# A change to a kernel

A Trainium2 kernel in Tile. Each change is traced through the code before it is run; then its result is given, and at the end why.

## The inputs

From the reference program:

~~~python
D_MODEL = 1024
BATCH = 1
SEQ = 1024
DEPTH = 1
HGRN_EXPAND = 128
HGRN_WIDTH = D_MODEL
HGRN_HEADS = HGRN_WIDTH // HGRN_EXPAND
HGRN_HEAD_V = HGRN_WIDTH // HGRN_HEADS
HGRN_CHUNK = 16
POOL_WINDOWS = (2, 4, 8, 16)
POOL_GROUPS = len(POOL_WINDOWS)
POOL_WIDTH = D_MODEL
POOL_GROUP_DIM = POOL_WIDTH // POOL_GROUPS
D_FF = 4 * D_MODEL
IN_COLS = 4 * HGRN_WIDTH + POOL_WIDTH + 2 * D_MODEL
DEEPNORM_ALPHA = (2.0 * DEPTH) ** 0.25
DEEPNORM_BETA = (8.0 * DEPTH) ** -0.25
LN_EPS = 1e-5
RMS_EPS = 1e-6
kernel_name = "hgrn2_multiscale_pool_gated_hybrid_deepnorm"
_drawn_inputs = setup_inputs
def setup_inputs(seed: int = 0) -> dict:
    key = jax.random.key(seed)
    ks = jax.random.split(key, 15)
    f32 = jnp.float32
    nrm = lambda k, s: jax.random.normal(k, s, f32)
    return {
        "x": nrm(ks[0], (BATCH, SEQ, D_MODEL)),
        "w_in": nrm(ks[1], (DEPTH, D_MODEL, IN_COLS)) * D_MODEL ** -0.5,
        "lb_logits": nrm(ks[2], (DEPTH + 1, HGRN_WIDTH)) * 0.5,
        "hgrn_norm_g": 1.0 + 0.05 * nrm(ks[3], (DEPTH, HGRN_WIDTH)),
        "w_a": nrm(ks[4], (DEPTH, HGRN_WIDTH, D_MODEL)) * HGRN_WIDTH ** -0.5,
        "w_pool": nrm(ks[5], (DEPTH, POOL_GROUPS, POOL_GROUP_DIM, POOL_GROUP_DIM)) * POOL_GROUP_DIM ** -0.5,
        "pool_scale": 1.0 + 0.05 * nrm(ks[6], (DEPTH, POOL_WIDTH)),
        "w_out": nrm(ks[7], (DEPTH, D_MODEL, D_MODEL)) * (D_MODEL ** -0.5) * DEEPNORM_BETA,
        "ln1_g": 1.0 + 0.05 * nrm(ks[8], (DEPTH, D_MODEL)),
        "ln1_b": 0.02 * nrm(ks[9], (DEPTH, D_MODEL)),
        "w_up": nrm(ks[10], (DEPTH, D_MODEL, D_FF)) * D_MODEL ** -0.5,
        "w_down": nrm(ks[11], (DEPTH, D_FF, D_MODEL)) * (D_FF ** -0.5) * DEEPNORM_BETA,
        "ln2_g": 1.0 + 0.05 * nrm(ks[12], (DEPTH, D_MODEL)),
        "ln2_b": 0.02 * nrm(ks[13], (DEPTH, D_MODEL)),
    }
def setup_inputs(seed=0):
    import zlib
    import numpy as np
    out = dict(_drawn_inputs(seed))
    spreads = {}
    factors = {'lb_logits': 6.24, 'hgrn_norm_g': 8.0, 'pool_scale': 4.593, 'ln1_b': 2.727, 'ln2_b': 2.755}
    for name, (base, spread) in spreads.items():
        noise = np.random.default_rng([zlib.crc32(name.encode()), seed]).standard_normal(out[name].shape)
        drawn = base * np.exp(spread * noise) if base else spread * noise
        out[name] = __import__('jax').numpy.asarray(drawn.astype(out[name].dtype))
    for name, factor in factors.items():
        out[name] = (out[name] * factor).astype(out[name].dtype)
    return out
~~~

## The kernel

This version passes the check below.

~~~python
import math
from contextlib import ExitStack, nullcontext
import concourse.bass as bass
import concourse.tile as tile
from concourse import mybir
from concourse.masks import make_identity
from concourse._compat import with_exitstack
F32 = mybir.dt.float32
F32R = mybir.dt.float32r
U32 = mybir.dt.uint32
AF = mybir.ActivationFunctionType
ALU = mybir.AluOpType
_TC = dict(schedule_with_timeline_sim=True)
P = 128
S = 1024
D = 1024
FF = 4096
KT = D // P
HEADS = 8
HALF = 512
CH = HALF // P
SUB = 16
NB = HALF // SUB
HALO = 16
LINE = 16
NW = 10
PRIO_LAST = 3000
QUARTER = HALF // 2
PRIO = 60
WINDOWS = (2, 4, 8, 16)
ALPHA = 2.0 ** 0.25
LN_EPS = 1e-5
RMS_EPS = 1e-6
QSCALE = float(P) ** -0.5
PSUM = bass.MemoryType.PSUM
@with_exitstack
def tile_hybrid_block(
    ctx: ExitStack,
    tc: tile.TileContext,
    x: bass.AP,
    w_in: bass.AP,
    lb_logits: bass.AP,
    hgrn_norm_g: bass.AP,
    w_a: bass.AP,
    w_pool: bass.AP,
    pool_scale: bass.AP,
    w_out: bass.AP,
    ln1_g: bass.AP,
    ln1_b: bass.AP,
    w_up: bass.AP,
    w_down: bass.AP,
    ln2_g: bass.AP,
    ln2_b: bass.AP,
    out: bass.AP,
):
    nc = tc.nc
    V, A, G, PE = nc.vector, nc.scalar, nc.gpsimd, nc.tensor
    x2, out2 = x[0], out[0]
    w_in, w_a, w_out, w_up, w_down, w_pool = (
        t[0] for t in (w_in, w_a, w_out, w_up, w_down, w_pool)
    )
    const = ctx.enter_context(tc.tile_pool(name="const", bufs=1))
    pp = ctx.enter_context(tc.tile_pool(name="pp", bufs=4, space=PSUM))
    hd = ctx.enter_context(tc.tile_pool(name="hd", bufs=1, space=bass.MemoryType.DRAM))
    stat = ctx.enter_context(tc.tile_pool(name="stat", bufs=1))
    pad = ctx.enter_context(tc.tile_pool(name="pad", bufs=1, side="right"))
    G.memset(pad.tile([P, 24], F32, name="pad_top"), 0.0)
    rows_scope, w_scope = ExitStack(), ExitStack()
    act = ctx.enter_context(tc.tile_pool(name="act", bufs=28))
    seq = [0]
    def nm(s):
        seq[0] += 1
        return f"{s}_{seq[0]}"
    def act_tile():
        return act.tile([P, 2, HALF], F32R, tag="act", name=nm("act"))
    def ps_tile(tag="pj", bufs=4):
        return pp.tile([P, HALF], F32, tag=tag, name=nm("ps_" + tag), bufs=bufs)
    def f(t):
        return t.bitcast(F32)
    def mm3(ps, terms):
        n = len(terms)
        for i, (wh, wl, xh, xl) in enumerate(terms):
            PE.matmul(ps, wh, xh, start=i == 0, stop=False)
            PE.matmul(ps, wh, xl, start=False, stop=False)
            PE.matmul(ps, wl, xh, start=False, stop=i == n - 1)
    def split_act(src):
        t = act_tile()
        hi, lo = t[:, 0], t[:, 1]
        A.copy(hi, src)
        V.tensor_sub(lo, src, f(hi))
        return hi, lo
    def split(src, tile_of):
        hi, lo = tile_of(), tile_of()
        A.copy(hi, src)
        V.tensor_sub(lo, src, f(hi))
        return hi, lo
    def split_into(t, src):
        A.copy(t[:, 0], src)
        V.tensor_sub(t[:, 1], src, f(t[:, 0]))
    ident = const.tile([P, P], F32, name="ident")
    make_identity(nc, ident)
    cmask = const.tile([P, P], F32, name="cmask")
    G.memset(cmask, 1.0)
    G.affine_select(
        out=cmask, in_=cmask, compare_op=ALU.is_ge, fill=0.0, base=0,
        pattern=[[1, P]], channel_multiplier=-1,
    )
    eps_rms = const.tile([P, 1], F32, name="eps_rms")
    G.memset(eps_rms, RMS_EPS)
    eps_ln = const.tile([P, 1], F32, name="eps_ln")
    G.memset(eps_ln, LN_EPS)
    inv_n = const.tile([P, HALO], F32, name="inv_n")
    for i in range(HALO):
        G.memset(inv_n[:, i : i + 1], 1.0 / (i + 1))
    r = [None] * 8
    xp = {name: [None] * CH for name in ("a11", "a12", "a22", "s1", "s2", "s3", "s4")}
    def transposed_parts(tiles, off, name, kp, tag):
        ps = ps_tile(tag, 2)
        for c in range(CH):
            PE.transpose(ps[:, c * P : (c + 1) * P], tiles[c][:, off + kp * P : off + (kp + 1) * P], ident)
        xp[name][kp] = act_tile()
        split_into(xp[name][kp], ps)
    s3_rows = [None] * CH
    def row_sums(t):
        a11, a12 = r[t - CH][:, :HALF], r[t - CH][:, HALF:]
        a21, a22 = r[t][:, :HALF], r[t][:, HALF:]
        s1, s3 = s1_rows[t - CH], s3_rows[t - CH]
        if s3 is None:
            V.tensor_add(s1, a21, a22)
            s3_rows[t - CH] = a21
            V.tensor_sub(a21, a11, a21)
            yield
        else:
            V.tensor_sub(s3, a11, a21)
            yield
            V.tensor_add(s1, a21, a22)
        V.tensor_sub(a11, s1, a11)
        yield
        V.tensor_sub(a12, a12, a11)
        yield
    def first_tokens(*names):
        for name in names:
            for kp in range(CH):
                transposed_parts(r[:CH], HALF if name == "a12" else 0, name, kp, "tr")
    def second_tokens(name, *tags):
        where = dict(s2=(r[:CH], 0), s3=(s3_rows, 0), s1=(s1_rows, 0), a22=(r[CH:], HALF), s4=(r[:CH], HALF))
        tiles, off = where[name]
        for kp in range(CH):
            transposed_parts(tiles, off, name, kp, tags[kp % len(tags)])
    def prod(ps, w, name, first):
        wh, wl = w
        for k in range(CH):
            th, tl = xp[name][k][:, 0], xp[name][k][:, 1]
            PE.matmul(ps, wh[:, k], th, start=first and k == 0, stop=False, skip_group_check=True)
            PE.matmul(ps, wh[:, k], tl, start=False, stop=False, skip_group_check=True)
            PE.matmul(ps, wl[:, k], th, start=False, stop=k == CH - 1, skip_group_check=True)
    def raw_tile():
        return wq.tile([P, CH, 2, P], F32, tag="raw", name=nm("raw"), bufs=2)
    def w_blocks(src, c1, c2, tile_of=raw_tile):
        raw = tile_of(), tile_of()
        def load(*which):
            for kh in range(2):
                rows_of = src[kh * HALF : (kh + 1) * HALF, :].rearrange("(k p) c -> p k c", p=P)
                if c2 == c1 + P and len(which) == 2:
                    done = nc.sync.dma_start(
                        out=raw[kh].rearrange("p k n c -> p k (n c)"), in_=rows_of[:, :, c1 : c1 + 2 * P]
                    )
                else:
                    for n in which:
                        c = (c1, c2)[n]
                        done = nc.sync.dma_start(out=raw[kh][:, :, n], in_=rows_of[:, :, c : c + P])
            return done
        return raw, load
    def loaded_blocks(*args):
        raw, load = w_blocks(*args)
        load(0, 1)
        return raw
    def w_tile():
        return wq.tile([P, CH, P], F32R, tag="w", name=nm("w"), bufs=NW)
    def w_part(src):
        return split(src, w_tile)
    def w_diff(a, b):
        t = wq.tile([P, CH, P], F32, tag="t", name=nm("t"), bufs=2)
        V.tensor_sub(t, a, b)
        return t
    n_c = [0]
    def c_wide():
        n_c[0] += 1
        pool, n = (wq, 2) if n_c[0] % 3 == 0 else (ca, 4)
        return pool.tile([P, HALF + 2 * HALO], F32, tag="c", name=nm("c"), bufs=n)[:, : HALO + HALF]
    spare = []
    def c_tile():
        return spare.pop() if spare else c_wide()[:, HALO:]
    def pair(raw, rooms, takes, pz_tag="pj", twin=False):
        b11, b12, b21, b22 = (raw[kh][:, :, n] for kh in range(2) for n in range(2))
        c, ps = {}, {}
        def copied(room, ps):
            t = room()
            A.copy(t, ps)
            return t
        def added(t, ps):
            V.tensor_add(t, t, ps)
            return t
        def t3():
            c["t"] = w_diff(b22, b12)
            return w_part(c["t"])
        def t2():
            V.tensor_add(c["t"], c["t"], b11)
            return w_part(c["t"])
        def t4():
            V.tensor_sub(c["t"], b21, c["t"])
            return w_part(c["t"])
        def t1():
            return w_part(w_diff(b12, b11))
        def p1(w):
            ps["a"] = ps_tile()
            prod(ps["a"], w, "a11", True)
            c[11] = copied(rooms[0], ps["a"])
        def p2(w):
            ps["c"] = ps_tile()
            prod(ps["c"], w, "a12", True)
        def p7(w):
            ps["z"] = ps_tile(pz_tag, 4 if pz_tag == "pj" else 2)
            prod(ps["z"], w, "s3", True)
            with tc.high_priority(PRIO):
                takes[0](added(c[11], ps["c"]))
                c[22] = copied(rooms[2], ps["z"])
        def p6(w):
            prod(ps["a"], w, "s2", False)
            with tc.high_priority(PRIO):
                c[21] = copied(rooms[1], ps["a"])
        def p4(w):
            prod(ps["z"], w, "a22", False)
            with tc.high_priority(PRIO):
                takes[2](added(c[21], ps["z"]))
        def p5(w):
            prod(ps["a"], w, "s1", False)
            with tc.high_priority(PRIO):
                takes[3](added(c[22], ps["a"]))
        def p3(w):
            prod(ps["a"], w, "s4", False)
            with tc.high_priority(PRIO):
                takes[1](ps["a"])
        def t0():
            return w_part(b11)
        def b_21():
            return w_part(b21)
        def b_22():
            return w_part(b22)
        return (
            ((t0,), ((t0, p1),)),
            ((b_21,), ((b_21, p2),)),
            *((((t3,), ((t3, p7),)), ((t2,), ((t2, p6),))) if twin else (((t3, t2), ((t2, p6), (t3, p7))),)),
            ((t4, t1) if twin else (t1, t4), ((t1, p5), (t4, p4))),
            ((b_22,), ((b_22, p3),)),
        )
    def run(*pairs, made=()):
        for i, steps in enumerate(zip(*pairs)):
            made_now = list(made[i]) if made else []
            if made_now:
                made_now.pop(0)()
            ws = [{operand: operand() for operand in operands} for operands, _ in steps]
            for n in range(len(ws[0])):
                if made_now:
                    made_now.pop(0)()
                for w, (_, products) in zip(ws, steps):
                    operand, product = products[n]
                    product(w[operand])
    def run_second(pairs, sums):
        def later(name, *tags, summed=False):
            def made():
                if summed:
                    for one in sums:
                        next(one)
                second_tokens(name, *tags)
            return made
        made = (
            (later("s3", "tr", "hg", summed=True), later("s2", "tr", summed=True)), (later("s1", "tr"),),
            (later("a22", "tr"), later("s4", "tr", summed=True)), (),
        )
        run(*(p[2:] for p in pairs), made=made)
    ca = ctx.enter_context(tc.tile_pool(name="ca", bufs=4, reuse_waits="tile"))
    s1_rows = [None] * CH
    wq = w_scope.enter_context(tc.tile_pool(name="wq", bufs=1, side="right", reuse_waits="tile"))
    with tc.tile_pool(name="xr", bufs=8, side="right", reuse_waits="tile") as xr:
        prm_r = xr.tile([32, P], F32, tag="prm", name="prm_r", bufs=1)
        nc.scalar.dma_start(out=prm_r[0:16, :], in_=lb_logits.rearrange("l (j p) -> (l j) p", p=P))
        nc.scalar.dma_start(out=prm_r[16:24, :], in_=hgrn_norm_g[0].rearrange("(j p) -> j p", p=P))
        nc.scalar.dma_start(out=prm_r[24:32, :], in_=pool_scale[0].rearrange("(j p) -> j p", p=P))
        prm = const.tile([P, 32], F32, name="prm")
        ps = ps_tile("tr", 2)
        PE.transpose(ps[:, 0:32], prm_r, ident[0:32, 0:32])
        V.tensor_copy(prm, ps[:, 0:32])
        g_col, pscale = prm[:, 16:24], prm[:, 24:32]
        lb = const.tile([P, 8], F32, name="lb")
        one_lb = const.tile([P, 8], F32, name="one_lb")
        e01 = const.tile([P, 16], F32, name="e01")
        V.tensor_max(lb, prm[:, 0:8], prm[:, 8:16])
        V.tensor_sub(e01[:, 0:8], prm[:, 0:8], lb)
        V.tensor_sub(e01[:, 8:16], prm[:, 8:16], lb)
        A.activation(e01, e01, AF.Exp)
        V.tensor_add(lb, e01[:, 0:8], e01[:, 8:16])
        V.reciprocal(lb, lb)
        V.tensor_mul(lb, lb, e01[:, 0:8])
        V.tensor_scalar(one_lb, lb, -1.0, 1.0, ALU.mult, ALU.add)
        for t in range(8):
            r[t] = xr.tile([P, D], F32, tag="xr", name=nm("xr"))
        s1_rows[:] = [xr.tile([P, HALF], F32, tag="s1", name=nm("s1"), bufs=CH) for _ in range(CH)]
        def load_x(t, i):
            w = slice(i * HALF, (i + 1) * HALF)
            nc.sync.dma_start(out=r[t][:, w], in_=x2[t * P : (t + 1) * P, w])
        blocks = [
            w_blocks(w_in, 0, D),
            w_blocks(w_in, 2 * D, 3 * D, lambda: xr.tile([P, CH, 2, P], F32, tag="raw", name=nm("raw"), bufs=2)),
        ]
        given = [[None] * 4 for _ in range(2)]
        def keep(n, i):
            def take(src):
                given[n][i] = src
            return take
        pairs = [
            pair(raw, (c_tile,) * 3, [keep(n, i) for i in range(4)], "hg", True) for n, (raw, _) in enumerate(blocks)
        ]
        for i in range(2):
            for t in range(CH):
                load_x(t, i)
            blocks[i][1](0)
        for t in range(CH, 8):
            for i in range(2):
                load_x(t, i)
        for _, load in blocks:
            load(1)
        for i, name in enumerate(("a11", "a12")):
            first_tokens(name)
            run(*(p[i : i + 1] for p in pairs))
        s3_rows[:] = [c_tile() for _ in range(CH)]
        run_second(pairs, [row_sums(t) for t in range(CH, 8)])
    def dram(name, width=HALF):
        return hd.tile([P, width], F32, tag=name, name=name)
    od = [[dram(f"o{h}_{u}") for u in range(2)] for h in range(HEADS)]
    gad = [[dram(f"ga{j}_{u}") for u in range(2)] for j in range(8)]
    gbd = [[dram(f"gb{j}_{u}") for u in range(2)] for j in range(8)]
    pod = [[dram(f"po{j}_{u}") for u in range(2)] for j in range(8)]
    pbd = [[dram(f"pb{j}_{u}") for u in range(2)] for j in range(8)]
    osd = {name: [dram(f"{name}_{kp}") for kp in range(CH)] for name in ("s1", "s2", "s3", "s4")}
    merged = [[None] * KT for _ in range(2)]
    def raw_rows(src, k2, cc):
        raw = raw_tile().rearrange("p k n c -> p (k n c)").rearrange("p (k c) -> p k c", c=HALF)
        rows_of = src[k2 * P : (k2 + 2) * P, cc * HALF : (cc + 1) * HALF].rearrange("(k p) c -> p k c", p=P)
        nc.sync.dma_start(out=raw, in_=rows_of)
        return raw
    def row_tile():
        return w_tile().rearrange("p k c -> p (k c)")
    def loaded(src, tile_of):
        t = tile_of()
        nc.sync.dma_start(out=t, in_=src)
        return t
    def o_operand(name):
        where = dict(a11=lambda kp: od[kp][0], a12=lambda kp: od[kp + CH][0], a22=lambda kp: od[kp + CH][1])
        for kp in range(CH):
            src = where[name](kp) if name in where else osd[name][kp]
            xp[name][kp] = act_tile()
            split_into(xp[name][kp], loaded(src, c_tile))
    def o_sums(kp, tile_of=c_tile):
        a11, a21, a12, a22 = (loaded(od[k][u], tile_of) for k, u in ((kp, 0), (kp, 1), (kp + CH, 0), (kp + CH, 1)))
        V.tensor_add(a22, a21, a22)
        V.tensor_sub(a21, a11, a21)
        V.tensor_sub(a11, a22, a11)
        V.tensor_sub(a12, a12, a11)
        for name, t in zip(("s3", "s2", "s1", "s4"), (a21, a11, a22, a12)):
            nc.sync.dma_start(out=osd[name][kp], in_=t)
    with tc.tile_pool(name="tmp", bufs=1, side="right", reuse_waits="tile") as tmp:
        starts = tmp.tile([P, NB // 2, SUB], F32, name="starts")
        G.memset(starts, 0.0)
        G.memset(starts[:, :, 0:1], 1.0)
        att = [tmp.tile([P, CH, P], F32, name=f"att{i}") for i in range(1)]
        for t in att:
            G.memset(t, 0.0)
        def tt(tag, bufs=1):
            return tmp.tile([P, HALF], F32, tag=tag, name=nm(tag), bufs=bufs)
        def small(tag, shape, bufs=2):
            n = math.prod(shape[1:])
            t = tmp.tile([P, max(n, LINE)], F32, tag=tag, name=nm(tag), bufs=bufs)[:, :n]
            return t if len(shape) == 2 else t.rearrange("p (a b) -> p a b", b=shape[2])
        def head_inputs(h):
            fs, qs, og, vs = ([None, None] for _ in range(4))
            def room(ring, tag):
                ring[1] = tt(tag, 3)
                return ring[1]
            def take_f(u):
                def take(src):
                    t = fs[u] = fs[u] or tt("f", 3)
                    A.activation(t, src, AF.Sigmoid)
                    A.activation(t, t, AF.Identity, bias=lb[:, h : h + 1], scale=one_lb[:, h : h + 1])
                return take
            def take_q(u):
                def take(src):
                    t = qs[u] = tt("q", 3)
                    A.activation(t, src, AF.Sigmoid)
                    V.scalar_tensor_tensor(t, src, QSCALE, t, ALU.mult, ALU.mult)
                return take
            def take_og(u):
                def take(src):
                    t = og[u] = og[u] or tt("og", 3)
                    A.activation(t, src, AF.Sigmoid)
                return take
            def take_v(u):
                def take(src):
                    ps = ps_tile("tr", 2)
                    for c in range(CH):
                        PE.transpose(ps[:, c * P : (c + 1) * P], src[:, c * P : (c + 1) * P], ident)
                    vs[u] = tmp.tile([P, CH, P], F32, tag="v", name=nm("v"), bufs=3)
                    A.copy(vs[u].rearrange("p c d -> p (c d)"), ps)
                return take
            takes = (take_q(0), take_f(0), take_q(1), take_f(1)), (take_v(0), take_og(0), take_v(1), take_og(1))
            if h == 0:
                for ts, srcs in zip(takes, given):
                    for i in (0, 2, 3, 1):
                        ts[i](srcs[i])
            else:
                run(pair(loaded_blocks(w_in, h * P, D + h * P), (c_tile, c_tile, lambda: room(fs, "f")), takes[0]))
                raw = loaded_blocks(w_in, 2 * D + h * P, 3 * D + h * P)
                run(pair(raw, (c_tile, c_tile, lambda: room(og, "og")), takes[1]))
            return fs, qs, og, vs
        def gates(j):
            spare = j == KT - 1
            rooms = [lambda tag=tag: tt(tag, 3) for tag in ("q", "f", "og")] if spare else (c_tile,) * 3
            def take(dst, src=None):
                def put(t):
                    s = (tt("v", 3) if spare else c_tile()) if src else t
                    A.activation(s, t, AF.Sigmoid)
                    nc.sync.dma_start(out=dst, in_=s)
                return put
            run(pair(
                loaded_blocks(w_in, 5 * D + j * P, 6 * D + j * P), rooms,
                (take(gad[j][0]), take(gbd[j][0], True), take(gad[j][1]), take(gbd[j][1])),
            ))
        def pool_products(g):
            tags = iter(("q", "f", "og", "v") * 3)
            def room():
                return tt(next(tags), 3)
            raw = raw_tile().rearrange("p k n c -> p (k n c)")[:, : 2 * 2 * P].rearrange("p (k c) -> p k c", c=2 * P)
            nc.sync.dma_start(out=raw, in_=w_pool[g].rearrange("(k p) c -> p k c", p=P))
            wh, wl = split(raw, lambda: w_tile().rearrange("p k c -> p (k c)").rearrange("p (k c) -> p k c", c=2 * P))
            for u in range(2):
                pl = [split(loaded(pod[2 * g + i][u], room), row_tile) for i in range(2)]
                for i in range(2):
                    w = slice(i * P, (i + 1) * P)
                    j = 2 * g + i
                    t = loaded(gbd[j][u], room)
                    ps = ps_tile("hg", 2)
                    mm3(ps, [(wh[:, c, w], wl[:, c, w], *pl[c]) for c in range(2)])
                    V.scalar_tensor_tensor(t, ps, pscale[:, j : j + 1], t, ALU.mult, ALU.mult)
                    nc.sync.dma_start(out=pbd[j][u], in_=t)
        def pooled(g):
            j, win = 2 * g, WINDOWS[g]
            def mean(c, u):
                for lo in (QUARTER, 0):
                    pv = c[:, lo : lo + HALO + QUARTER]
                    cur = pv
                    for lev in range(g + 1):
                        s = 1 << lev
                        nx = small("pA" if lev % 2 == 0 else "pC", [P, HALO + QUARTER + HALO], 1)[:, : HALO + QUARTER]
                        V.tensor_add(nx[:, 2 * s - 1 :], cur[:, 2 * s - 1 :], cur[:, s - 1 : HALO + QUARTER - s])
                        cur = nx
                    n = HALO
                    if u == 0 and lo == 0:
                        n += win - 1
                        V.tensor_mul(cur[:, HALO:n], cur[:, HALO:n], inv_n[:, : win - 1])
                        V.tensor_sub(pv[:, HALO:n], cur[:, HALO:n], pv[:, HALO:n])
                    V.scalar_tensor_tensor(pv[:, n:], cur[:, n:], 1.0 / win, pv[:, n:], ALU.mult, ALU.subtract)
            def put(c, i, u):
                nc.sync.dma_start(out=pod[j + i][u], in_=c[:, HALO:])
            wide = [[None, None], [None, None]]
            before = small("bef", [P, HALO])
            def room(i, u):
                wide[i][u] = c_wide()
                return wide[i][u][:, HALO:]
            def first(c, i):
                G.memset(c[:, :HALO], 0.0)
                mean(c, 0)
                put(c, i, 0)
            def second(c, i):
                mean(c, 1)
                put(c, i, 1)
            def take_11(_):
                c = wide[0][0]
                A.copy(before, c[:, HALF:])
                first(c, 0)
            def take_21(_):
                c = wide[0][1]
                A.copy(c[:, :HALO], before)
                second(c, 0)
            def take_12(ps):
                c, c22 = c_wide(), wide[1][1]
                A.copy(c[:, HALO:], ps)
                A.copy(c22[:, :HALO], c[:, HALF:])
                first(c, 1)
                second(c22, 1)
            run(pair(
                loaded_blocks(w_in, 4 * D + j * P, 4 * D + (j + 1) * P),
                (lambda: room(0, 0), lambda: room(0, 1), lambda: room(1, 1)), (take_11, take_12, take_21, lambda _: None),
            ))
        def blk(t):
            return t.rearrange("p (b s) -> p b s", s=SUB)
        def pairs_of(t):
            return t.rearrange("p (b e s) -> p b e s", e=2, s=SUB)
        def half64(t, e):
            return t.rearrange("p (c e b s) -> p c e b s", e=2, b=2, s=2 * SUB)[:, :, e]
        def bc(a, shape):
            return a.unsqueeze(len(a.shape)).to_broadcast(shape)
        def hgrn(h, u, ft, q, v, og, state):
            fd = tt("tA")
            for i in range(2):
                w = slice(i * QUARTER, (i + 1) * QUARTER)
                V.tensor_tensor_scan(fd[:, w], starts.rearrange("p b s -> p (b s)"), ft[:, w], 1.0, ALU.max, ALU.mult)
            k = ft
            A.activation(k, ft, AF.Identity, bias=cmask[:, P - 1 : P], scale=-1.0)
            r = tt("tC")
            for i in range(CH):
                w = slice(i * P, (i + 1) * P)
                V.reciprocal(r[:, w], fd[:, w])
            T = small("T", [P, NB])
            G.tensor_copy(T, blk(fd)[:, :, SUB - 1])
            T2 = T.rearrange("p (b e) -> p b e", e=2)
            p32 = small("p32", [P, CH, 4])
            p32f = p32.rearrange("p c b -> p (c b)")
            G.tensor_mul(p32f, T2[:, :, 0], T2[:, :, 1])
            p64 = small("p64", [P, CH, 2])
            p32p = p32f.rearrange("p (b e) -> p b e", e=2)
            G.tensor_mul(p64.rearrange("p c e -> p (c e)"), p32p[:, :, 0], p32p[:, :, 1])
            dec = small("dec", [P, CH])
            G.tensor_mul(dec, p64[:, :, 0], p64[:, :, 1])
            eq = small("eq", [P, CH, 4])
            G.memset(eq[:, :, 0:1], 1.0)
            G.tensor_copy(eq[:, :, 1], p32[:, :, 0])
            G.tensor_copy(eq[:, :, 2], p64[:, :, 0])
            G.tensor_mul(eq[:, :, 3], p64[:, :, 0], p32[:, :, 2])
            ek = small("ek", [P, CH, 4])
            G.memset(ek[:, :, 3:4], 1.0)
            G.tensor_copy(ek[:, :, 2], p32[:, :, 3])
            G.tensor_copy(ek[:, :, 1], p64[:, :, 1])
            G.tensor_mul(ek[:, :, 0], p64[:, :, 1], p32[:, :, 1])
            V.tensor_mul(q, q, fd)
            kc = tt("tD")
            V.tensor_mul(kc, k, r)
            kr = tt("tE")
            V.tensor_mul(blk(kr), blk(kc), bc(T, [P, NB, SUB]))
            A.copy(pairs_of(kc)[:, :, 0], pairs_of(kr)[:, :, 0])
            qc = tt("tF")
            A.copy(pairs_of(qc)[:, :, 1], pairs_of(q)[:, :, 1])
            V.tensor_mul(
                pairs_of(qc)[:, :, 0], pairs_of(q)[:, :, 0],
                bc(pairs_of(r)[:, :, 0, SUB - 1], [P, NB // 2, SUB]),
            )
            V.tensor_mul(pairs_of(q)[:, :, 1], pairs_of(q)[:, :, 1], bc(T2[:, :, 0], [P, NB // 2, SUB]))
            V.tensor_mul(pairs_of(kr)[:, :, 0], pairs_of(kr)[:, :, 0], bc(T2[:, :, 1], [P, NB // 2, SUB]))
            q64 = tmp.tile([P, CH, 2, 32], F32, tag="q64", name=nm("q64"))
            k64 = tmp.tile([P, CH, 2, 32], F32, tag="k64", name=nm("k64"))
            A.copy(q64[:, :, 0], half64(q, 1)[:, :, 0])
            V.tensor_mul(q64[:, :, 1], half64(q, 1)[:, :, 1], bc(p32[:, :, 2], [P, CH, 32]))
            A.copy(k64[:, :, 1], half64(kr, 0)[:, :, 1])
            V.tensor_mul(k64[:, :, 0], half64(kr, 0)[:, :, 0], bc(p32[:, :, 1], [P, CH, 32]))
            qi = tt("tA")
            b32 = lambda t: t.rearrange("p (b s) -> p b s", s=32)
            V.tensor_mul(b32(qi), b32(q), bc(eq.rearrange("p c b -> p (c b)"), [P, 16, 32]))
            ke = tt("tC")
            V.tensor_mul(b32(ke), b32(kr), bc(ek.rearrange("p c b -> p (c b)"), [P, 16, 32]))
            pt = ps_tile("tr", 2)
            for c in range(CH):
                PE.transpose(pt[:, c * P : (c + 1) * P], ke[:, c * P : (c + 1) * P], ident)
            ket = tt("tH")
            A.copy(ket, pt)
            ds = ps_tile("hg", 2)
            for c in range(CH):
                PE.matmul(ds[:, c * P : (c + 1) * P], ket[:, c * P : (c + 1) * P], v[:, c], start=True, stop=True)
            st = tt("st", 2)
            for c in range(CH):
                o = st[:, c * P : (c + 1) * P]
                if state is None and c == 0:
                    V.tensor_copy(o, ds[:, 0:P])
                else:
                    prev = state[:, 3 * P :] if c == 0 else st[:, (c - 1) * P : c * P]
                    V.scalar_tensor_tensor(o, prev, dec[:, c : c + 1], ds[:, c * P : (c + 1) * P], ALU.mult, ALU.add)
            sc = ps_tile("hg", 2)
            for c in range(CH):
                w = slice(c * P, (c + 1) * P)
                PE.matmul(sc[:, w], kc[:, w], qc[:, w], start=True, stop=True)
            for c in range(CH):
                PE.matmul(
                    sc[0:64, c * P + 64 : (c + 1) * P],
                    k64[:, c].rearrange("p a b -> p (a b)"),
                    q64[:, c].rearrange("p a b -> p (a b)"),
                    start=True, stop=True,
                )
            for c in range(CH):
                for b in (0, 2):
                    lo = c * P + b * 32
                    PE.matmul(
                        sc[b * 32 : b * 32 + 32, lo + 32 : lo + 64],
                        kr[:, lo : lo + 32], q[:, lo + 32 : lo + 64], start=True, stop=True,
                    )
            at = att[(2 * h + u) % 1]
            V.copy_predicated(
                at, cmask.bitcast(U32).unsqueeze(1).to_broadcast([P, CH, P]),
                sc.rearrange("p (c t) -> p c t", t=P),
            )
            o = ps_tile("hg", 2)
            for c in range(CH):
                w = slice(c * P, (c + 1) * P)
                first = state is None and c == 0
                PE.matmul(o[:, w], at[:, c], v[:, c], start=True, stop=first)
                if not first:
                    prev = state[:, 3 * P :] if c == 0 else st[:, (c - 1) * P : c * P]
                    PE.matmul(o[:, w], qi[:, w], prev, start=False, stop=True)
            ss = small("ss", [P, CH])
            on = tt("tH")
            for c in range(CH):
                w = slice(c * P, (c + 1) * P)
                A.activation(on[:, w], o[:, w], AF.Square, accum_out=ss[:, c : c + 1])
            A.activation(ss, ss, AF.Sqrt, bias=eps_rms, scale=1.0 / P)
            V.reciprocal(ss, ss)
            for c in range(CH):
                w = slice(c * P, (c + 1) * P)
                A.activation(on[:, w], o[:, w], AF.Copy, scale=ss[:, c : c + 1])
            pt = ps_tile("tr", 2)
            for c in range(CH):
                PE.transpose(pt[:, c * P : (c + 1) * P], on[:, c * P : (c + 1) * P], ident)
            V.scalar_tensor_tensor(og, pt, g_col[:, h : h + 1], og, ALU.mult, ALU.mult)
            nc.sync.dma_start(out=od[h][u], in_=og)
            return st
        EXTRAS = {(h, 1): (("pooled", h),) for h in range(4)}
        EXTRAS[4, 1] = (("gates", 0),)
        EXTRAS[5, 1] = ("gates", 1), ("o_sums", 0)
        EXTRAS[6, 1] = ("gates", 2), ("gates", 3), ("o_sums", 1)
        EXTRAS[7, 0] = (
            ("gates", 4), ("pool_products", 0), ("gates", 5), ("pool_products", 1), ("gates", 6), ("pool_products", 2),
            ("o_sums", 2), ("gates", 7), ("pool_products", 3),
        )
        nxt = head_inputs(0)
        for h in range(HEADS):
            fs, qs, og, vs = nxt
            state = None
            for u in range(2):
                with tc.high_priority(PRIO_LAST) if (h, u) == (HEADS - 1, 1) else nullcontext():
                    state = hgrn(h, u, fs[u], qs[u], vs[u], og[u], state)
                    if (h, u) == (HEADS - 1, 1):
                        tags = iter(("tD", "tE", "tF", "tC"))
                        o_sums(h - CH, lambda: tt(next(tags)))
                if h + 1 < HEADS and u:
                    nxt = head_inputs(h + 1)
                for what, j in EXTRAS.get((h, u), ()):
                    dict(gates=gates, pooled=pooled, pool_products=pool_products, o_sums=o_sums)[what](j)
    wo = []
    def out_row(raw, tile_of):
        hi, lo = tile_of()
        A.copy(hi, raw)
        V.tensor_sub(lo, raw, f(hi))
        wo.append((hi, lo))
    def parts_of(tile_of):
        def two():
            t = tile_of()
            return t[:, 0], t[:, 1]
        return two
    with tc.tile_pool(name="mg", bufs=1, side="right", reuse_waits="tile") as mg:
        def mg_tile(tag, bufs):
            return lambda: mg.tile([P, HALF], F32, tag=tag, name=nm(tag), bufs=bufs)
        parked = {}
        def gated(j, u, park):
            def take(src):
                t = loaded(gad[j][u], mg_tile("ga", 11))
                V.tensor_mul(t, t, src)
                V.tensor_add(t, t, loaded(pbd[j][u], mg_tile("gb", 3)))
                if park:
                    parked[u, j] = t
                else:
                    merged[u][j] = split_act(t)
            return take
        def mg_raw():
            return mg.tile([P, CH, 2, P], F32, tag="raw", name=nm("raw"), bufs=2)
        def a_pair(p):
            raw = loaded_blocks(w_a, 2 * p * P, (2 * p + 1) * P, mg_raw if p % 2 else raw_tile)
            room = mg_tile("room", 4)
            takes = [gated(2 * p + i, u, p < 2) for u in range(2) for i in range(2)]
            return pair(raw, (c_tile, room, room), takes, "hg", True)
        def unpark(*which):
            for u, j in which:
                merged[u][j] = split_act(parked[u, j])
        def out_rows_of(*ks):
            for k in ks:
                out_row(loaded(w_out[k * P : (k + 1) * P, :HALF], mg_tile("row", 2)), parts_of(act_tile))
        names = (("a11",), ("a12",), ("s3",), ("s2",), ("s1", "a22"), ("s4",))
        two = [a_pair(p) for p in range(2)]
        for i, of in enumerate(names):
            for name in of:
                o_operand(name)
            run(*(p[i : i + 1] for p in two))
        two = [a_pair(p) for p in range(2, 4)]
        then = (
            lambda: unpark((0, 0), (0, 1), (0, 2), (0, 3)), lambda: out_rows_of(0, 1, 2, 3), lambda: out_rows_of(4, 5, 6, 7),
            lambda: None, lambda: None, lambda: None,
        )
        for i, after in enumerate(then):
            run(*(p[i : i + 1] for p in two))
            after()
        unpark((1, 0), (1, 1), (1, 2), (1, 3))
    rows = rows_scope.enter_context(tc.tile_pool(name="rows", bufs=8, reuse_waits="tile"))
    def stats(t, cc, st):
        V.bn_stats(st[:, cc], t[:, cc * HALF : (cc + 1) * HALF])
    def layer_norm(t, st, gamma, beta, fast=0):
        mv = stat.tile([P, 4], F32, tag="lmv", name=nm("lmv"), bufs=4)
        mean, rstd = mv[:, 0:1], mv[:, 2:3]
        V.bn_aggr(mv[:, 0:2], st)
        A.activation(rstd, mv[:, 1:2], AF.Sqrt, bias=eps_ln)
        if fast:
            parts = [slice(i, i + D // fast) for i in range(0, D, D // fast)]
            for w in parts:
                V.scalar_tensor_tensor(t[:, w], t[:, w], mean, gamma[:, w], ALU.subtract, ALU.mult)
            V.reciprocal(rstd, rstd)
            for w in parts:
                V.scalar_tensor_tensor(t[:, w], t[:, w], rstd, beta[:, w], ALU.mult, ALU.add)
            return
        V.reciprocal(rstd, rstd)
        V.tensor_scalar(mv[:, 3:4], mean, rstd, -1.0, ALU.mult, ALU.mult)
        A.activation(t, t, AF.Identity, bias=mv[:, 3:4], scale=rstd)
        V.tensor_mul(t, t, gamma)
        G.tensor_add(t, t, beta)
    def stat_tile():
        return stat.tile([P, 2, 6], F32, tag="lst", name=nm("lst"), bufs=8)
    def ln_params(tile_of, *srcs):
        out = []
        for src in srcs:
            out.append(tile_of())
            nc.scalar.dma_start(out=out[-1], in_=src.to_broadcast([P, D]))
        return out
    NP = FF // P // 2
    hid = [[hd.tile([P, HALF], F32, tag=f"h{i}_{s}", name=f"h{i}_{s}") for s in range(7)] for i in range(NP)]
    xd = [hd.tile([P, D], F32, tag=f"x{t}", name=f"x{t}") for t in range(8)]
    s1_rows[:] = [c_tile() for _ in range(CH)]
    s3_rows[:] = [None] * CH
    with tc.tile_pool(name="wo", bufs=1, side="right", reuse_waits="tile") as mp:
        st1 = [None] * 8
        g1, b1 = ln_params(lambda: f(act_tile()).rearrange("p a b -> p (a b)"), ln1_g, ln1_b)
        for k2 in range(0, KT, 2):
            raw = raw_rows(w_out, k2, 1)
            for k in range(2):
                n = len(wo)
                out_row(raw[:, k], (
                    (lambda: (row_tile(), row_tile())) if n < 10 else
                    parts_of(act_tile if n < 12 else lambda: mp.tile([P, 2, HALF], F32R, tag="wo", name=nm("wo"), bufs=4))
                ))
        def mix(t, cc):
            u, c = divmod(t, CH)
            if cc == 0:
                r[t] = rows.tile([P, D], F32, tag="rows", name=nm("r"))
                st1[t] = stat_tile()
                nc.sync.dma_start(out=r[t], in_=x2[t * P : (t + 1) * P, :])
            ps = ps_tile()
            w = slice(c * P, (c + 1) * P)
            mm3(ps, [(merged[u][k][0][:, w], merged[u][k][1][:, w], *wo[cc * KT + k]) for k in (0, 1, 2, 3, 4, 6, 5, 7)])
            rc = r[t][:, cc * HALF : (cc + 1) * HALF]
            V.scalar_tensor_tensor(rc, rc, ALPHA, ps, ALU.mult, ALU.add)
            stats(r[t], cc, st1[t])
            if cc == 1:
                layer_norm(r[t], st1[t], g1, b1, 2 if t >= 6 else 0)
                for i in range(2 if t == 7 else 1):
                    w = slice(i * HALF, (i + 1) * HALF) if t == 7 else slice(0, D)
                    nc.sync.dma_start(out=xd[t][:, w], in_=r[t][:, w])
                if CH <= t < 7:
                    list(row_sums(t))
        for cc in range(2):
            for t in range(CH):
                mix(t, cc)
        first_tokens("a11", "a12")
        for t in range(CH, 8):
            for cc in range(2):
                mix(t, cc)
    M = 4
    def down_rows(b, out):
        rows_of = w_down[b * M * 2 * P : (b + 1) * M * 2 * P, :].rearrange("(n s p) c -> s p n c", s=2, p=P)
        def load(s, n, behind):
            with tc.issue_after(behind.ins):
                nc.sync.dma_start(out=out[s][:, n : n + 2], in_=rows_of[s][:, n : n + 2])
        return [lambda behind, s=s, n=n: load(s, n, behind) for s in range(2) for n in range(0, M, 2)]
    with tc.tile_pool(name="up", bufs=1, side="right", reuse_waits="tile") as up:
        n_c[0] = 0
        def c_wide():
            n_c[0] += 1
            pool, n = ((ca, 4), (up, 4), (ca, 4), (up, 4), (wq, 2))[n_c[0] % 5]
            return pool.tile([P, HALF + 2 * HALO], F32, tag="c", name=nm("c"), bufs=n)[:, : HALO + HALF]
        def up_raw_tile():
            return up.tile([P, CH, 2, P], F32, tag="raw", name=nm("raw"), bufs=2)
        def relu2(t, src):
            A.activation(t, src, AF.Relu)
            A.activation(t, t, AF.Square)
            return t
        def units(i, raw):
            h = [None] * 4
            def put(slot, t):
                nc.sync.dma_start(out=hid[i][slot], in_=t)
            def take(n):
                def take(src):
                    h[n] = relu2(c_tile() if n == 1 else src, src)
                return take
            def last(src):
                take(1)(src)
                h11, h12, h21, h22 = h
                s1 = c_tile()
                V.tensor_add(s1, h21, h22)
                put(4, s1)
                put(3, h22)
                V.tensor_sub(h21, h11, h21)
                put(5, h21)
                put(0, h11)
                s2 = c_tile()
                V.tensor_sub(s2, s1, h11)
                put(2, s2)
                s4 = c_tile()
                V.tensor_sub(s4, h12, s2)
                put(1, h12)
                put(6, s4)
            return pair(raw, (c_tile,) * 3, (take(0), last, take(2), take(3)), "hg", i < 2)
        def up_blocks(i):
            return w_blocks(w_up, i * 2 * P, i * 2 * P + P, (raw_tile, up_raw_tile, lambda: room_raw.pop())[2 if i == 2 else i % 2])
        blocks = [up_blocks(i) for i in range(2)]
        for _, load in blocks:
            load(0, 1)
        pairs = [units(i, raw) for i, (raw, _) in enumerate(blocks)]
        for p in pairs:
            run(p[:2])
        run_second(pairs, [row_sums(7)])
        rows_scope.close()
        fw = ctx.enter_context(tc.tile_pool(name="fw", bufs=1, reuse_waits="tile"))
        ws0 = [fw.tile([P, M, D], F32, tag="draw", name=nm("draw"), bufs=2) for _ in range(2)]
        room_raw = [ws0[0][:, n : n + 1].rearrange("p m (k n c) -> p (m k) n c", k=CH, n=2) for n in range(2)]
        for i in range(2, NP):
            raw, load = up_blocks(i)
            if i == 2:
                spare[:] = [ws0[1][:, n // 2, n % 2 * HALF : (n % 2 + 1) * HALF] for n in range(7)]
            w_load = load(0, 1)
            if i == NP - 2:
                for part in down_rows(0, ws0):
                    part(w_load)
            run(units(i, raw))
        def high_low(tile_of):
            return tile_of(), tile_of()
        hf = [f(act_tile()) for _ in range(2)]
        dh = [high_low(act_tile) for _ in range(4)]
        dw = [high_low(act_tile) for _ in range(4)]
        t1, t2 = f(act_tile()), [f(act_tile()) for _ in range(2)]
        touched, h_load = set(), []
        def turn(ring):
            ring.append(ring.pop(0))
            return ring[-1]
        def add_to(t, n, ps):
            y = r[t][:, n * HALF : (n + 1) * HALF]
            if (t, n) not in touched:
                V.scalar_tensor_tensor(y, y, ALPHA, ps, ALU.mult, ALU.add)
                touched.add((t, n))
            else:
                V.tensor_add(y, y, ps)
        def quarters(ws, g):
            return [ws[s][:, g * 2 : g * 2 + 2, n * HALF : (n + 1) * HALF] for s in range(2) for n in range(2)]
        def parts(hi, lo, src):
            A.copy(hi, src)
            V.tensor_sub(lo, src, f(hi))
            return hi, lo
        steps = (
            ("p1", 0, 1, True, (0, 0)), ("p7", 5, 0, True, (1, 1)), ("p6", 2, 1, False, (1, 0)),
            ("p4", 3, 0, False, (1, 0)), ("p5", 4, 1, False, (1, 1)), ("p3", 6, 1, False, (0, 1)),
            ("p2", 1, 0, True, (0, 0)),
        )
        NBLK = NP // M
        banks = [[ps_tile() for _ in range(CH)], [ps_tile(tag, 2) for tag in ("hg", "hg", "tr", "tr")]]
        ws = ws0
        def down_operands(b, name, slot):
            ops = []
            for g in range(2):
                h, (hh, hl), (wh, wl) = turn(hf), turn(dh), turn(dw)
                for p in range(2):
                    h_load[:] = [nc.sync.dma_start(out=h[:, p], in_=hid[b * M + g * 2 + p][slot])]
                b11, b12, b21, b22 = quarters(ws, g)
                if name == "p7":
                    V.tensor_sub(t2[g], b22, b12)
                elif name == "p6":
                    V.tensor_add(t2[g], t2[g], b11)
                elif name == "p4":
                    V.tensor_sub(t2[g], b21, t2[g])
                elif name == "p5":
                    V.tensor_sub(t1, b12, b11)
                src = dict(p1=b11, p2=b21, p7=t2[g], p6=t2[g], p4=t2[g], p5=t1, p3=b22)[name]
                ops.append((*parts(hh, hl, h), *parts(wh, wl, src)))
            return ops
        def down_tile(ops, chain, fresh, c):
            ps = banks[1 - chain][c]
            w = slice(c * P, (c + 1) * P)
            for n in range(M):
                hh, hl, wh, wl = (t[:, n % 2] for t in ops[n // 2])
                PE.matmul(ps, hh[:, w], wh, start=fresh and n == 0, stop=False, skip_group_check=True)
                PE.matmul(ps, hh[:, w], wl, start=False, stop=False, skip_group_check=True)
                PE.matmul(ps, hl[:, w], wh, start=False, stop=n == M - 1, skip_group_check=True)
            return ps
        def load_y(u):
            for t in range(u * CH, u * CH + CH):
                r[t] = (
                    f(act_tile()).rearrange("p a b -> p (a b)") if t < 7 else dr.tile([P, D], F32, tag="y7", name="y7")
                )
                nc.gpsimd.dma_start(out=r[t], in_=xd[t])
        name, slot, chain, fresh, (u, nh) = steps[0]
        ops = down_operands(0, name, slot)
        done = [(c, down_tile(ops, chain, fresh, c)) for c in range(CH)]
        ops = down_operands(0, *steps[1][:2])
        load_y(0)
        for c, ps in done:
            add_to(c, nh, ps)
    def last_norm(t):
        mv = stat.tile([P, 4], F32, tag="lmv", name=nm("lmv"), bufs=4)
        if t == CH - 1:
            V.bn_aggr(mv[:, 0:2], st1[t])
            A.activation(mv[:, 2:3], mv[:, 1:2], AF.Sqrt, bias=eps_ln)
        else:
            junk = dr.tile([P, D], F32, tag="junk", name=nm("junk"))
            A.activation(junk, r[t], AF.Copy, accum_out=mv[:, 3:4])
            A.activation(mv[:, 0:1], mv[:, 3:4], AF.Copy, scale=-1.0 / D)
            A.activation(junk, r[t], AF.Square, bias=mv[:, 0:1], accum_out=mv[:, 1:2])
            A.activation(mv[:, 2:3], mv[:, 1:2], AF.Sqrt, bias=eps_ln, scale=1.0 / D)
        n = 2 if t == CH - 1 else 1
        parts = [slice(i, i + D // n) for i in range(0, D, D // n)]
        for w in parts:
            op = ALU.subtract if t == CH - 1 else ALU.add
            V.scalar_tensor_tensor(r[t][:, w], r[t][:, w], mv[:, 0:1], g2[:, w], op, ALU.mult)
        V.reciprocal(mv[:, 2:3], mv[:, 2:3])
        for w, eng in zip(parts, (nc.sync, nc.scalar)):
            V.scalar_tensor_tensor(r[t][:, w], r[t][:, w], mv[:, 2:3], b2[:, w], ALU.mult, ALU.add)
            eng.dma_start(out=out2[t * P : (t + 1) * P, w], in_=r[t][:, w])
    w_scope.close()
    dr = ctx.enter_context(tc.tile_pool(name="dr", bufs=1, side="right", reuse_waits="tile"))
    hf.append(dr.tile([P, 2, HALF], F32, tag="hf", name=nm("hf")))
    load_y(1)
    for b in range(NBLK):
        if b:
            ws = ws_nxt
        last = b == NBLK - 1
        if last:
            for ring in (dh, dw):
                t = fw.tile([P, M, 2, HALF], F32R, tag="draw", name=nm("dx"), bufs=2)
                ring[:0] = [(t[:, n], t[:, n + 1]) for n in (0, 2)]
        for i, (name, slot, chain, fresh, (u, nh)) in enumerate(steps):
            if b == 0 and i == 0:
                continue
            if i == 2 and not last:
                ws_nxt = [(fw if b % 2 else dr).tile([P, M, D], F32, tag="draw", name=nm("draw"), bufs=2) for _ in range(2)]
                draws = down_rows(b + 1, ws_nxt)
            if i > 2 and not last and draws:
                draws.pop(0)(h_load[0])
            if i == 2 and last:
                g2, b2 = ln_params(lambda: dr.tile([P, D], F32, tag="ln", name=nm("ln"), bufs=2), ln2_g, ln2_b)
            if last and name == "p3":
                break
            if b or i > 1:
                ops = down_operands(b, name, slot)
            for c in range(CH):
                t = u * CH + c
                add_to(t, nh, down_tile(ops, chain, fresh, c))
                if last and name == "p5":
                    last_norm(t)
    ends = steps[-2:]
    ops = [down_operands(NBLK - 1, name, slot) for name, slot, *_ in ends]
    for i, c in ((0, 0), (0, 1), (1, 0), (0, 2), (1, 1), (1, 2), (0, 3), (1, 3)):
        _, _, chain, fresh, (_, nh) = ends[i]
        ps = down_tile(ops[i], chain, fresh, c)
        with tc.high_priority(PRIO) if c == CH - 1 else nullcontext():
            add_to(c, nh, ps)
            if c == CH - 1:
                st1[c] = st1[c] if i else stat_tile()
                stats(r[c], nh, st1[c])
            if i:
                last_norm(c)
_INS = [
    "x", "w_in", "lb_logits", "hgrn_norm_g", "w_a", "w_pool", "pool_scale", "w_out",
    "ln1_g", "ln1_b", "w_up", "w_down", "ln2_g", "ln2_b",
]
_OUTS = [((1, 1024, 1024), "float32")]
def kernel(**inputs):
    import numpy as _np
    import concourse.bacc as _bacc
    import concourse.tile as _tile
    from concourse import mybir as _mybir
    from concourse.bass_utils import run_bass_kernel_spmd as _run
    nc = _bacc.Bacc("TRN2", target_bir_lowering=False, num_devices=1)
    arrays, args = {}, []
    for name in _INS:
        a = _np.ascontiguousarray(inputs[name])
        arrays[f"in_{name}_dram"] = a
        args.append(nc.dram_tensor(f"in_{name}_dram", a.shape, _mybir.dt.from_np(a.dtype), kind="ExternalInput").ap())
    for i, (shape, dtype) in enumerate(_OUTS):
        dt = _mybir.dt.from_np(_np.dtype(dtype))
        args.append(nc.dram_tensor(f"out_{i}_dram", shape, dt, kind="ExternalOutput").ap())
    with _tile.TileContext(nc, **_TC) as tc:
        tile_hybrid_block(tc, *args)
    r = _run(nc, [arrays], core_ids=[0])
    got = tuple(r.results[0][f"out_{i}_dram"] for i in range(len(_OUTS)))
    return got[0]
~~~

## The check

Each version is built for the chip and then run in the instruction-level simulator with its race detector on. The run must end, and the outputs must be finite and agree with the reference within bounds. A version can fail by a data race, a semaphore race, a deadlock, NaN or inf, wrong values, a read of memory that it has not written, or a refusal by the build. The simulator fills memory that was never written with NaN and refuses most reads of bytes that still belong to an earlier tile. Tile gives a tile its slot at its first write; tiles of one tag take their slots in the order in which the code first writes them, while other ready work may be reordered; a deadlock over slots is found when the kernel is built.

## Change 1, to the kernel above

~~~diff
--- before.py
+++ after.py
@@ -435,10 +435,10 @@
                 loaded_blocks(w_in, 5 * D + j * P, 6 * D + j * P), rooms,
                 (take(gad[j][0]), take(gbd[j][0], True), take(gad[j][1]), take(gbd[j][1])),
             ))
-        def pool_products(g):
+        def early_products(g):
             tags = iter(("q", "f", "og", "v") * 3)
-            def room():
-                return tt(next(tags), 3)
+            pool_products(g, lambda: tt(next(tags), 3))
+        def pool_products(g, room, *where):
             raw = raw_tile().rearrange("p k n c -> p (k n c)")[:, : 2 * 2 * P].rearrange("p (k c) -> p k c", c=2 * P)
             nc.sync.dma_start(out=raw, in_=w_pool[g].rearrange("(k p) c -> p k c", p=P))
             wh, wl = split(raw, lambda: w_tile().rearrange("p k c -> p (k c)").rearrange("p (k c) -> p k c", c=2 * P))
@@ -448,7 +448,7 @@
                     w = slice(i * P, (i + 1) * P)
                     j = 2 * g + i
                     t = loaded(gbd[j][u], room)
-                    ps = ps_tile("hg", 2)
+                    ps = ps_tile(*where)
                     mm3(ps, [(wh[:, c, w], wl[:, c, w], *pl[c]) for c in range(2)])
                     V.scalar_tensor_tensor(t, ps, pscale[:, j : j + 1], t, ALU.mult, ALU.mult)
                     nc.sync.dma_start(out=pbd[j][u], in_=t)
@@ -634,8 +634,8 @@
         EXTRAS[5, 1] = ("gates", 1), ("o_sums", 0)
         EXTRAS[6, 1] = ("gates", 2), ("gates", 3), ("o_sums", 1)
         EXTRAS[7, 0] = (
-            ("gates", 4), ("pool_products", 0), ("gates", 5), ("pool_products", 1), ("gates", 6), ("pool_products", 2),
-            ("o_sums", 2), ("gates", 7), ("pool_products", 3),
+            ("gates", 4), ("early_products", 0), ("gates", 5), ("early_products", 1), ("gates", 6), ("early_products", 2),
+            ("o_sums", 2), ("gates", 7),
         )
         nxt = head_inputs(0)
         for h in range(HEADS):
@@ -650,7 +650,7 @@
                 if h + 1 < HEADS and u:
                     nxt = head_inputs(h + 1)
                 for what, j in EXTRAS.get((h, u), ()):
-                    dict(gates=gates, pooled=pooled, pool_products=pool_products, o_sums=o_sums)[what](j)
+                    dict(gates=gates, pooled=pooled, early_products=early_products, o_sums=o_sums)[what](j)
     wo = []
     def out_row(raw, tile_of):
         hi, lo = tile_of()
@@ -679,7 +679,7 @@
         def mg_raw():
             return mg.tile([P, CH, 2, P], F32, tag="raw", name=nm("raw"), bufs=2)
         def a_pair(p):
-            raw = loaded_blocks(w_a, 2 * p * P, (2 * p + 1) * P, mg_raw if p % 2 else raw_tile)
+            raw = loaded_blocks(w_a, 2 * p * P, (2 * p + 1) * P, raw_tile if p % 2 else mg_raw)
             room = mg_tile("room", 4)
             takes = [gated(2 * p + i, u, p < 2) for u in range(2) for i in range(2)]
             return pair(raw, (c_tile, room, room), takes, "hg", True)
@@ -695,6 +695,8 @@
             for name in of:
                 o_operand(name)
             run(*(p[i : i + 1] for p in two))
+            if i == 1:
+                pool_products(3, mg_tile("ga", 11), "tr", 2)
         two = [a_pair(p) for p in range(2, 4)]
         then = (
             lambda: unpark((0, 0), (0, 1), (0, 2), (0, 3)), lambda: out_rows_of(0, 1, 2, 3), lambda: out_rows_of(4, 5, 6, 7),
~~~

### Trace

1. The diff, hunk by hunk.
   - Hunk 1: the old `pool_products(g)` becomes `early_products(g)`, which passes a room lambda to `pool_products(g, room, *where)`. The body still takes one `raw_tile()` (pool wq, tag "raw", bufs=2) and w tiles.
   - Hunk 2: the product bank changes from `ps_tile("hg", 2)` to `ps_tile(*where)`, which is tag "pj" with 4 bufs when `where` is empty.
   - Hunk 3: EXTRAS[7, 0] loses the product step for g=3 and renames the others.
   - Hunk 4: the dispatch dict is renamed to match.
   - Hunk 5: in `a_pair`, even p now uses `mg_raw` (pool mg, tag "raw", bufs=2) and odd p uses `raw_tile` (pool wq).
   - Hunk 6: after i == 1 of the first pair of `a_pair`s, `pool_products(3, mg_tile("ga", 11), "tr", 2)` is traced.

2. Names and room counts. `early_products` is looked up in the dict under the name EXTRAS uses. `pool_products` is defined inside the `with ... as tmp` body but is a local of the whole function, so the call in the mg block resolves. Its body names `raw_tile`, `w_tile`, `row_tile`, `pod`, `gbd`, `pbd` and `pscale`, none of which lives in tmp. The tag iterator gives 12 names; one call uses 2 + 2 rooms for each u, so 8. No StopIteration arises.

3. PSUM for the early products. Tags are pj 4, hg 2 and tr 2, which is 8 banks. An early product follows a finished `run(pair(...))` of gates in code order. That pair's ps tiles have all their accessors traced before the product asks for a pj bank. Each product bank is read once, by `V.scalar_tensor_tensor(t, ps, ...)`, and is then free. The output is [P, 512] F32, one bank. In the mg call tag "tr" has no other live tile, since `o_operand` transposes nothing. PSUM closes.

4. Data for g=3. `pod[6]` and `pod[7]` are written by `pooled(3)` at (3, 1). `gbd[6]` and `gbd[7]` are written by gates 6 and 7 at (7, 0). All of this is traced before the mg block. `pbd[6]` and `pbd[7]` are read by `gated(6, ...)` and `gated(7, ...)`, which belong to `a_pair(3)`, built and run after the call. The producers therefore come first in trace order and Tile tracks the DRAM tiles. No unwritten read is found.

5. Tag "ga". The call takes 8 tiles from a ring of 11: per u, two `pod` loads and two `gbd` loads. At that moment no `gated` take has run, because the first take sits in p7 at i = 2. The later parked ones number 8, and these 8 are transient. The ring itself is enough.

6. Tag "raw" in wq: who holds its two slots when the call is traced? `two = [a_pair(p) for p in range(2)]` executes `loaded_blocks(w_a, ...)` at once.
   - p = 0 now takes two tiles from mg.
   - p = 1 takes two tiles from wq through `raw_tile`: raw[0] holding b11 and b12, raw[1] holding b21 and b22.
   
   Both are written by DMA there, so both wq slots belong to pair 1. The last wq raw tiles before them, those of gates(7), have all their readers traced already.

7. How long does pair 1 keep them? With twin=True the six steps are:
   - i=0: t0 reads b11.
   - i=1: b_21 reads b21.
   - i=2: t3 reads b22 and b12.
   - i=3: t2 reads b11.
   - i=4: t4 reads b21, and t1 reads b12 and b11.
   - i=5: b_22 reads b22.
   
   Raw[0] is released only after t1 at i=4, and raw[1] only after b_22 at i=5.

8. The new call comes between i=1 and i=2. Its `raw = raw_tile()...` followed by `nc.sync.dma_start(out=raw, in_=w_pool[g]...)` is a third wq raw tile with bufs=2. It must wait for raw[0] of pair 1 at the earliest. Waiting is harmless if the readers at i=2 to i=4 can be scheduled ahead of it. Can they?

9. The next line of the call is `wh, wl = split(raw, lambda: w_tile()...)`, which first-writes two tiles of tag "w" from the pool raw. Tiles of one tag are first written in code order. Pair 0's and pair 1's t3 at i=2 end in `return w_part(c["t"])`, whose `A.copy(hi, src)` first-writes a later tile of the same tag "w". That write has to follow the pool's wh and wl, and those need the DMA into the pool raw.

10. Can pair 1's remaining raw readers avoid tag "w"?
    - t3's `w_diff(b22, b12)` writes tag "t" (2 bufs, one each for pair 0 and pair 1), so it may run.
    - t2's `V.tensor_add(c["t"], c["t"], b11)` overwrites c["t"], so it must follow the readers of c["t"] inside t3's `w_part`, and these wait on "w". It cannot run.
    - t4's subtraction, which reads b21, is on the same chain.
    - t1's `w_diff(b12, b11)` needs a third "t" tile while both are still held for t2 and t4. It cannot run either.
    - b_22 at i=5 copies b22 directly into a "w" tile. It is blocked.
    
    So neither raw[0] nor raw[1] is ever released.

11. The cycle is closed: pool raw DMA → release of pair 1's raw[0] (t1) or raw[1] (b_22) → w tiles of i=2 and later → first write of the pool's wh and wl → pool raw DMA. The number of w slots, 10, does not loosen it, because the tie is first-write order and not shortage. Priority does not help either, since no alternative raw slot exists: mg's two raws are another pool's.

12. Does the parity swap of hunk 5 matter for the cycle? With p = 0 in wq the third request would meet the same two held slots, so the swap only changes which pair holds them. For p = 2 and 3 the raws come after all readers of pairs 0 and 1 in the code, so that part alone would be served.

13. Remaining places. The mg "raw" tag already existed with 2 bufs and "ga" with 11, so no space grows. Operand legality: the products are F32R matmuls into a PSUM bank, as in the early calls, and VectorE has a single PSUM tensor input `ps`, which agrees with the Trainium skill's "PSUM — Partial Sum Buffer" page (at most one PSUM tensor input). Nothing else fails earlier.

14. Weighing. The only fault found is the slot cycle on wq "raw" and "w", which does not depend on the schedule and would be met when the kernel is built. Data, PSUM and names close. The forecast is a deadlock over slots, found by the build.

Verdict before the run: it deadlocks (chance of passing: 4 in 100).

### Result

The version deadlocked.

~~~text
DeadlockException: Deadlock detected!
Tile raw_1411_7040 (needed by I-7041, InstDMACopy from kernel.py::443) is waiting for a slot of tag 'raw' of pool 'wq' (bufs=2); all of that tag's slots are held by raw_1379_6924, raw_1380_6925.
Tile ga_1498_7342 (needed by I-7343, InstDMACopy from kernel.py::356) is waiting for a slot of tag 'ga' of pool 'mg' (bufs=11); all of that tag's slots are held by ga_1414_7046, ga_1417_7052, ga_1420_7058, ga_1422_7069, ga_1424_7080, ga_1427_7086, ga_1430_7092, ga_1432_7103, ga_1449_7160, ga_1453_7182, ga_1496_7323.
Tile raw_1520_7450 (needed by I-7452, InstDMACopy from kernel.py::165) is waiting for a slot of tag 'raw' of pool 'mg' (bufs=2); all of that tag's slots are held by raw_1377_6920, raw_1378_6921.
Tile row_1546_7552 (needed by I-7553, InstDMACopy from kernel.py::356) is waiting for a slot of tag 'row' of pool 'mg' (bufs=2); all of that tag's slots are held by row_1542_7542, row_1544_7547.
Tile t_1488_7293 (needed by I-7294, InstTensorTensor from kernel.py::184) is waiting for a slot of tag 't' of pool 'wq' (bufs=2); all of that tag's slots are held by t_1442_7134, t_1445_7140.
Tile gb_1503_7383 (needed by I-7384, InstDMACopy from kernel.py::356) is waiting for a slot of tag 'gb' of pool 'mg' (bufs=3); all of that tag's slots are held by gb_1497_7326, gb_1499_7345, gb_1501_7364.
Tile act_1532_7496 (needed by I-7497, InstTensorCopy from kernel.py::89) is waiting for a slot of tag 'act' of pool 'act' (bufs=28); all of that tag's slots are held by act_1381_6928, act_1383_6933, act_1385_6938, act_1387_6943, act_1397_6986, act_1399_6991, act_1401_6996, act_1403_7001, act_1434_7114, act_1436_7119, act_1438_7124, act_1440_7129, act_1456_7190, act_1458_7195, act_1460_7200, act_1462_7205, act_1470_7248, act_1472_7253, act_1474_7258, act_1476_7263, act_1478_7268, act_1480_7273, act_1482_7278, act_1484_7283, act_1504_7386, act_1506_7391, act_1508_7396, act_1510_7401.
[cut]
~~~

## Trying a fix

Steps 8 to 11 found it. raw_1411_7040 is the third "raw" request on 'wq' (bufs=2); raw_1379_6924 and raw_1380_6925 are pair 1's blocks. The waits on 't' (t_1488_7293) and 'ga' (ga_1498_7342) follow. The call for g=3 needs its weight room elsewhere.

~~~diff
--- before.py
+++ after.py
@@ -440,5 +440,6 @@
             pool_products(g, lambda: tt(next(tags), 3))
         def pool_products(g, room, *where):
-            raw = raw_tile().rearrange("p k n c -> p (k n c)")[:, : 2 * 2 * P].rearrange("p (k c) -> p k c", c=2 * P)
+            raw = room() if where else raw_tile().rearrange("p k n c -> p (k n c)")[:, : 2 * 2 * P]
+            raw = raw.rearrange("p (k c) -> p k c", c=2 * P)
             nc.sync.dma_start(out=raw, in_=w_pool[g].rearrange("(k p) c -> p k c", p=P))
             wh, wl = split(raw, lambda: w_tile().rearrange("p k c -> p (k c)").rearrange("p (k c) -> p k c", c=2 * P))
~~~

The late call's weights take one "ga" tile of exactly 512 columns, so its "w" writes wait for no raw slot of pair 1. Its nine "ga" tiles fit the 11 slots and depend on no later step, and no pool grows. The two "tr" banks are free while the pairs hold all four "pj" banks. The remaining risk is a second fault hidden behind the deadlock, since pairs and products now share the ten "w" slots; the order there looks closed. Chance of passing: 88 in 100.

The patched version passed the check.

The pass bears out the slot cycle on "raw" of 'wq' and shows that the call's nine "ga" tiles, a count taken from the code, fit the ring; the patched version was not run on a chip. The patch cures the fault: the late call's weights need no slot that pair 1 holds. It keeps the whole change and gives up one more "ga" slot for a time. The "row" ring of `mg`, also 512 columns wide and first used by `out_rows_of` later, looks like another place. The parity swap was not tested alone.

## Why change 1 failed

The deciding rule comes from the check's description: tiles of one tag are first written in code order, whatever slots are free. So no later "w" tile can pass the product's weights.

Before the change every product was traced after a finished `gates` pair and before any `w_a` block was loaded. No "raw" holder then had a reader still to come that needed a later "w" tile.

On a chip. The build stops while the instructions are being ordered, so no program exists and nothing reaches a chip.

The trace in hindsight. The trace's verdict was right. Steps 8 to 11 decided it, and they hold. The message bears out step 10 on the third "t" tile. It is cut, and no line on tag "w" is printed, so that link of the cycle rests on the code. The full "ga" ring does not contradict step 5: by the order of the numbers in their names, its 11 holders are likely the call's 8 tiles, unable to finish, plus 3 of `gated`. The waits on 'gb', 'row', 'act' and the 'raw' of `mg` are likely consequences. The patched version supports the closures on names, data and PSUM in steps 2 to 4, and with one "ga" tile more the ring was still enough. Step 12's claim about the opposite parity was not run.

To carry over. When a block of work is moved between the steps of a loop whose inputs were loaded beforehand, count who still holds each ring it draws from, and check whether their last readers need tiles of a tag that the moved block must first-write earlier.
